# A change to a kernel

A Trainium2 kernel in raw Bass. Each change is traced through the code before it is run; then its result is given, and at the end why.

## The inputs

From the reference program:

~~~python
D_MODEL = 1024
BATCH = 1
SEQ = 512
DEPTH = 2
GRID_W = 64
CTX_LEN = 256
HEAD_DIM = 64
ROPE_THETA = 10000.0
Q_BLOCK = 128
MLA_HEADS = 8
MLA_Q_RANK = 256
MLA_KV_RANK = 128
MLA_NOPE = 64
MLA_ROPE = 32
MLA_V = 64
SWA_HEADS = 8
SWA_KV_HEADS = 2
SWA_GROUP = SWA_HEADS // SWA_KV_HEADS
WINDOW = 128
DIFF_HEADS = D_MODEL // (2 * HEAD_DIM)
D_FF = 2816
ALPHA = (2 * DEPTH) ** 0.25
BETA = (8 * DEPTH) ** -0.25
LN_EPS = 1e-5
RMS_EPS = 1e-6
NEG_INF = -1e30
N_EVEN = (DEPTH + 1) // 2
N_ODD = DEPTH // 2
EVEN_Q_SIZES = (MLA_Q_RANK, SWA_HEADS * HEAD_DIM)
EVEN_KV_SIZES = (MLA_KV_RANK, MLA_ROPE, SWA_KV_HEADS * HEAD_DIM, SWA_KV_HEADS * HEAD_DIM)
EVEN_Q_COLS = sum(EVEN_Q_SIZES)
EVEN_IN = EVEN_Q_COLS + sum(EVEN_KV_SIZES)
EVEN_OUT = MLA_HEADS * MLA_V + SWA_HEADS * HEAD_DIM
DIFF_QK_COLS = DIFF_HEADS * 2 * HEAD_DIM
ODD_IN = 3 * DIFF_QK_COLS
ODD_OUT = DIFF_HEADS * 2 * HEAD_DIM
DEPTH_2 = 1
SSM_WIDTH = D_MODEL // 2
SSM_GROUP = 16
SSM_STATE = 64
DT_MIN = 1e-3
def setup_inputs(seed=0):
    out = dict(first_inputs(seed))
    for name, value in second_inputs(seed + 1).items():
        if name != "x":
            out[name + "_2"] = value
    return out
def setup_inputs(seed=0):
    import zlib
    import numpy as np
    out = dict(_drawn_inputs(seed))
    spreads = {}
    factors = {'b_mod': 7.227,
     'ln1_g': 2.992,
     'ln1_b': 2.835,
     'ln2_g': 3.077,
     'ffn_conv_b': 8.0,
     'mla_q_norm': 8.0,
     'mla_w_qb': 5.814,
     'mla_kv_norm': 8.0,
     'swa_sink': 31.842,
     'diff_lam_q1': 8.0,
     'diff_lam_k1': 5.751,
     'diff_lam_q2': 38.0,
     'diff_lam_k2': 64.0,
     'diff_subln_g': 64.0,
     'mix_norm_g_2': 2.919,
     'ssm_lam_re_2': 200.0,
     'q_norm_g_2': 29.467,
     'k_norm_g_2': 30.691,
     'cmp_pe_2': 12.269,
     'ffn_norm_g_2': 13.573,
     'ln2_b': 4.091,
     'ssm_lam_im_2': 42.776,
     'ssm_b_re_2': 57.928,
     'ssm_b_im_2': 57.464,
     'ssm_c_re_2': 57.408,
     'ssm_c_im_2': 57.296,
     'ssm_log_dt_2': 44.368}
    for name, (base, spread) in spreads.items():
        noise = np.random.default_rng([zlib.crc32(name.encode()), seed]).standard_normal(out[name].shape)
        drawn = base * np.exp(spread * noise) if base else spread * noise
        out[name] = jnp.asarray(drawn.astype(out[name].dtype))
    for name, factor in factors.items():
        out[name] = (out[name] * factor).astype(out[name].dtype)
    return out
~~~

## The kernel

This version passes the check below. Parts that the changes do not touch are left out, as marked.

~~~python
import math
from contextlib import ExitStack
import numpy as np
import concourse.bass as bass
from concourse import mybir
F32 = mybir.dt.float32
F32R = mybir.dt.float32r
I32 = mybir.dt.int32
ALU = mybir.AluOpType
ACT = mybir.ActivationFunctionType
AX_X = mybir.AxisListType.X
P = 128
D = 1024
KD = D // P
S, L = 512, 256
# ... lines 16 to 19 left out
HD = 64
# ... lines 21 to 32 left out
NSA_H = 8
# ... lines 34 to 37 left out
HALF = 12
# ... lines 39 to 58 left out
def mod1_chunks(half, m, down=False):
    if down:
        step = HALF - 1 + m if half == 0 else None
    else:
        step = m - 1 if half == 0 else m - 1 + KD
    steps_ = MF - 1 + KD
    return range(0) if step is None or step < 0 else range(48 * step // steps_, 48 * (step + 1) // steps_)
IN2 = ([("u", m) for m in range(4)] + [("cb", m) for m in range(4)]
       + [(w, m) for m in range(4) for w in ("cc", "cx")]
# ... lines 68 to 75 stand in the diff
CHUNKS = S // STEP
TURNED_AT = {14: (3, 2), 15: (1,), 17: (0,)}
EARLY = 2 * KD
def mod_steps():
    steps, given = [], {0: EARLY, 1: 0}
    def step(where, layer, n):
# ... lines 82 to 84 left out
    for n in range(9):
        step(("even", n), 0, 1)
    for n in range(1, 24):
        step(("swa", n), 0, 1)
    for half, ms in halves():
        for down, tiles_ in ((False, ms), (True, range(KD if half == 0 else 0))):
            for m in tiles_:
                if mod1_chunks(half, m, down):
                    step(("ffn", half, down, m), 1, len(mod1_chunks(half, m, down)))
    step(("ffn", 1, True, 0), 1, 0)
# ... lines 95 to 102 left out
    for key in IN2:
# ... lines 104 to 122 left out
    at, out = 0, {}
# ... lines 124 to 129 left out
def build(nc, io, known):
# ... lines 131 to 136 left out
    with ExitStack() as ctx:
        def sb(name, shape, dt=F32):
            return ctx.enter_context(nc.sbuf_tensor(name, shape, dt))
        X = sb("X", [P, KD, T])
# ... lines 141 to 144 left out
        Y = sb("Y", [P, Y_N])
# ... lines 146 to 158 left out
        PSA = ctx.enter_context(nc.psum_tensor("PSA", [P, PS_RING, 1024], F32))
        PSF = PSA[:].rearrange("p a b -> p (a b)")
        PS = [PSA[:, i, :] for i in range(PS_RING)] + [PSF[:, 3584:4096], PSF[:, 3072:3584],
                                                       PSF[:, 512:1024], PSF[:, 1536:2048],
                                                       PSF[:, 2560:3072]]
        PAIR_T = PSF[:, 2048:3584]
        def const(name, rows=slice(0, P)):
            a, n = C_AT[name]
            return C[rows, a:a + n]
        def par(name, lo=0, n=None, rows=slice(0, P)):
            a, m = P_AT[name]
            return PR[rows, a + lo:a + lo + (m - lo if n is None else n)]
# ... lines 171 to 194 left out
        cmp_weights = sem("cmp_weights")
# ... lines 196 to 204 left out
        head_columns_set = sem("head_columns_set")
        head_squared = sem("head_squared")
        input_ready = sem("input_ready")
        kcmp_normed = sem("kcmp_normed")
# ... lines 209 to 237 left out
        psum_filled = [sem(f"psum_filled{i}") for i in range(len(PS))]
        psum_drained = [sem(f"psum_drained{i}") for i in range(len(PS))]
# ... lines 240 to 242 left out
        def one(name, key=None):
            given[name] = given.get(name, 0) + 1
            known[name, key] = given[name]
            return 1
        def value(name, key=None):
            return known.get((name, key), 1)
        def take(key, at=None):
            if at is None:
                given["jobs"] = given.get("jobs", -1) + 1
                at = given["jobs"] % PS_RING
            given["slot", at] = given.get(("slot", at), 0) + 1
            known["job", key] = (at, given["slot", at])
        def slot(key):
            return known.get(("job", key), (0, 1))[0]
        def turn(key):
            return known.get(("job", key), (0, 1))[1]
# ... lines 259 to 262 left out
        def w_last_job(key, *chunk):
            known["chunk", w_index[chunk]] = ("job", key)
# ... lines 265 to 284 left out
        def part(buf, at, *dims):
            n = int(np.prod(dims))
            v = buf[:, at:at + n]
            if len(dims) == 1:
                return v
            names = "abcd"[:len(dims)]
            return v.rearrange(f"p ({' '.join(names)}) -> p {' '.join(names)}",
                               **dict(zip(names, dims)))
# ... lines 293 to 316 left out
        MEANS = {T: part(Y, 16896, P), S: HTMP[:, 0, S:S + P]}
        ROOTS = {T: part(Y, 17024, P), S: HTMP[:, 0, S + P:T]}
        ROOTS2, MIX_SUM = HTMP[:, 1, S:S + P], HTMP[:, 1, S + P:T]
        SQUARES = {"ln1_0": (part(Y, 10240, KD, S), part(Y, 8192, KD, L)),
# ... lines 321 to 325 left out
        for m, at, rest in ((4, 0, 7680), (5, 2048, 8192), (6, 4096, 8704), (7, 10240, 17664)):
# ... lines 327 to 333 left out
        for chunk, buf, at in ((("up", 0, 1), YS, 12288), (("gate", 0, 2), YS, 14336),
                               (("diff_in", 3), YS, 10240), (("diff_in", 4), YS, 12288),
                               (("up", 1, 1), HS, 8192), (("gate", 1, 2), HS, 10240),
                               (("in2", "u", 3), YS, 0), (("in2", "cb", 0), YS, 2048),
                               (("up", 2, 1), YS, 16384), (("gate", 2, 2), YS, 12288)):
# ... lines 339 to 352 left out
        QN = part(Y, 0, 4, S)
# ... lines 354 to 357 left out
        XKV = part(Y, 5120, 2, 16, 32)
# ... lines 359 to 364 left out
        OBJ = [OB[:, j] for j in range(STEP - 1)] + [part(Y, 0, 2, SSM_T, 32)]
# ... lines 366 to 371 stand in the diff
        ETMP = part(C, spare + S, S)
# ... lines 373 to 375 left out
        HK = part(Y, 16128, 2, 32)
        KCS = part(Y, 16192, 64)
        KC = part(Y, 16256, 32)
        GT = part(Y, 16288, 4, 24)
        SSMW = part(Y, 16384, 4, SSM_T, 32)
        BB = SSMW[:, 0:2]
        BP = {3: BB, 2: part(H32, 8192, 2, SSM_T, 32), 1: part(H32, 9216, 2, SSM_T, 32)}
# ... lines 383 to 386 left out
        NP = [part(Y, at, 1024) for at in (8192, 9216, 10240, 14848)]
        NPT = (part(Y, 11264, 1024), part(Y, 13824, 1024))
        PC = part(Y, 12288, 4, 8, 16)
        PCT = part(Y, 12800, S)
        VC = part(Y, 13312, 8, HD)
# ... lines 392 to 526 left out
        def _(pe):
            def mm(out, lhsT, rhs, first, last):
                return pe.matmul(out, lhsT, rhs, start=first, stop=last)
# ... lines 530 to 684 left out
            def column_sums(key, what, r, ks):
                lo, n, _ = norm_ranges(key)[r]
                q = n // 4
                for k in ks:
                    if k == 0:
                        fixed((key, what, r), 5)
                    if what == "mean":
                        tile_ = made_by(key, r, k)
                        pe.wait_ge(psum_drained[slot(tile_)], turn(tile_))
                        src = X[:, k, lo:lo + n]
                    else:
                        pe.wait_ge(squared, value("squared", (key, r, k)))
                        src = SQUARES[key][r][:, k, :]
# ... lines 698 to 709 left out
            def spread(key, what, r):
# ... lines 711 to 713 left out
                if what == "mean":
                    pe.wait_ge(psum_drained[5], turn((key, "mean", r)))
                    src = MEANS[whole(key)]
                elif what == "inverse":
                    pe.wait_ge(inverted, value("inverted", (key, r)))
                    src = ROOTS[whole(key)]
                else:
                    pe.wait_ge(second_inverted, value("second_inverted", (key, r)))
                    src = ROOTS2
# ... lines 723 to 726 left out
            def two_passes(key, run, first, then):
# ... lines 728 to 730 left out
                for m in ms:
                    run(m, 0, None)
                    if m == ms[0]:
                        pe.wait_ge(psum_drained[3], given["slot", 3])
                        if key == "ln2_1":
                            fixed(("mix_constant",), 4)
                            pe.wait_ge(mix_sums, value("mix_sums", "constant"))
                            mm(PS[4][:, 0:1], const("m1024"), eps[:, 2:3], True, True).then_inc(psum_filled[4], 1)
# ... lines 739 to 761 left out
            def rotate(key, src, name="rot64", rows=slice(0, P)):
# ... lines 763 to 766 left out
                mm(ps[rows, 0:S], const(name, rows), src, True, True).then_inc(psum_filled[slot((key, "rot"))], 1)
            def pair_attention(units, score, values):
# ... lines 769 to 782 left out
                def transposes(u, n):
# ... lines 784 to 788 left out
                    for t in range(2):
                        pe.wait_ge(psum_drained[slot((u, "scores", t))], turn((u, "scores", t)))
                        rows = pair_rows(u, n, t)
# ... lines 792 to 795 left out
                def output(u, n):
# ... lines 797 to 810 left out
                    inverse = pair_stat(n)[2]
# ... lines 812 to 1117 left out
            def chunk_inputs(q):
                keys = [("bu", q, h) for h in range(2)]
# ... lines 1120 to 1125 left out
                for ri in range(2):
                    for j in range(STEP):
                        for r in range(4):
                            key, rows = keys[r // 2], slice(32 * r, 32 * r + 32)
# ... lines 1130 to 1134 left out
            def lag_kernels():
# ... lines 1136 to 1140 left out
                for later in range(2):
                    if later:
                        pe.wait_ge(observed, value("observed", 2))
                    for q in range(4):
                        for ri in range(2):
                            for r in range(4):
                                i, rows = 4 * q + r, slice(32 * r, 32 * r + 32)
# ... lines 1148 to 1151 left out
                                else:
                                    ins = mm(half[:, q // 2, :], BB[:, ri, i, :], SSMW[:, 2 + ri, i, :],
                                             ri == 0, ri == 1)
                ins.then_inc(psum_filled[slot(key)], 1)
            def read_out(q):
                key = ("y", q)
                pe.wait_ge(kernels_ready, value("kernels_ready"))
                take(key)
# ... lines 1160 to 1162 left out
                for l in range(STEP):
                    mm(ps[:, :, l:STEP], lag_kernel(l, q), u[:, :, 0:STEP - l], l == 0, False)
                pe.wait_ge(observed, value("observed", 3))
                pe.wait_ge(states_ready, value("states_ready", q))
                for j in range(STEP):
                    for ri in range(2):
                        for r in range(4):
                            ins = mm(ps[32 * r:32 * r + 32, 1:CHUNKS, j], OBJ[j][:, ri, 4 * q + r, :],
                                     XB[q % 2][:, ri, r * CHUNKS:(r + 1) * CHUNKS - 1],
                                     False, j == STEP - 1 and ri == 1)
# ... lines 1173 to 1201 stand in the diff
                    pe.wait_ge(psum_drained[slot(key)], turn(key) - 1)
                pe.wait_ge(head_columns_set, value("head_columns_set"))
                for j in jobs:
                    pe.wait_ge(qk_squared, value("qk_squared", QK_JOBS[j]))
                for q in range(4):
                    for g, j in enumerate(jobs):
                        ins = mm(PS[slot(key)][32 * g:32 * g + 32, 0:P], PICK[:, 30 - 2 * q:62 - 2 * q],
                                 QSQ[:, j % 4, q * P:(q + 1) * P], q == 0, q == 3)
                ins.then_inc(psum_filled[slot(key)], 1)
            def norm_spread(which, jobs, ats):
                pe.wait_ge(head_inverse_ready, value("head_inverse_ready", which))
                for at in ats:
                    key = ("inverse", which, at)
                    take(key, at)
                    if turn(key) > 1:
# ... lines 1217 to 1223 stand in the diff
                            out = PS[at][:, (g % 2) * S + q * P:(g % 2) * S + q * P + P]
                            for h in range(2):
                                c = 32 * g + 2 * q + h
                                ins = mm(out[HD * h:HD * h + HD, :],
                                         const("ident", rows)[:, c:c + 1].broadcast_to((32, HD)),
                                         HEAD_ROOTS[rows, which, :], True, True)
                    ins.then_inc(psum_filled[at], 1)
# ... lines 1231 to 1259 stand in the diff
                pe.wait_ge(cmp_weights, value("cmp_weights"))
                take(key, 5)
# ... lines 1262 to 1264 left out
                for i in range(4):
                    ins = pe.transpose(ps[:, i * P:(i + 1) * P],
                                       PC[:, i, :, :].rearrange("p a b -> p (a b)"), const("ident"))
                ins.then_inc(psum_filled[slot(key)], 1)
            def values_and_gates(between):
# ... lines 1270 to 1279 stand in the diff
                    w = parts(chunk, VG_N)
                    for t in range(4):
                        key = ("vg_out", t // 2)
                        for k in range(3 if c < 2 else 2):
                            x = [HS2[:, a, 3 * c + k, t * P:(t + 1) * P] for a in range(2)]
                            at = (t % 2) * S
                            ins = products(PS[slot(key)][:, at:at + VG_N], x, (w[:, 0, k], w[:, 1, k]),
# ... lines 1287 to 1292 stand in the diff
                    else:
                        w_last_job(("vg_out", 1), *chunk)
# ... lines 1295 to 1304 stand in the diff
                if n % 4 == 3 and n < 12:
                    chunk_inputs(n // 4 + 1)
                if n == 3:
# ... lines 1308 to 1325 stand in the diff
                key = (u, "scores")
                if n < 2:
                    keys = ("inverse", 1, 0)
                    pe.wait_ge(psum_drained[slot(keys)], turn(keys))
                take(key, n % 2)
                if turn(key) > 1:
                    pe.wait_ge(psum_drained[slot(key)], turn(key) - 1)
                for t in range(2):
                    r = slice(HD * t, HD * t + HD)
                    ins = mm(PS[slot(key)][:, t * S:t * S + nsa_width(u)], QN[r, p, i * P:(i + 1) * P],
                             (KSL, KWN)[b][r, 0:nsa_width(u)], True, True)
                ins.then_inc(psum_filled[slot(key)], 1)
            def nsa_turn(u, n):
                key, i = (u, "turned"), u[2]
                take(key, 2)
# ... lines 1341 to 1343 left out
                for t in range(2):
                    for c in range(i + 1):
                        at = (t * (i + 1) + c) * P
                        ins = pe.transpose(PS[slot(key)][:, at:at + P],
                                           NP[n % 4][:, t * S + c * P:t * S + c * P + P], const("ident"))
                ins.then_inc(psum_filled[slot(key)], 1)
            def nsa_output(u, n):
                _, p, i, b = u
                key = ("nsa_out", p)
                if i == b == 0:
                    take(key, 4 + p % 2)
                    if turn(key) > 1:
                        pe.wait_ge(psum_drained[slot(key)], turn(key) - 1)
                outs = [PS[slot(key)][HD * t:HD * t + HD, i * P:(i + 1) * P] for t in range(2)]
                if b == 0:
                    for t in range(2):
                        mm(outs[t], VC[:, 2 * p + t, :], PCT[:, i * P:(i + 1) * P], True, False)
                pe.wait_ge(psum_drained[slot((u, "turned"))], turn((u, "turned")))
                for c in range(i + 1):
                    for t in range(2):
                        at = (t * (i + 1) + c) * P
                        ins = mm(outs[t], (VSL, VWN)[b][:, c, t * HD:(t + 1) * HD],
                                 NPT[n % 2][:, at:at + P], False, b == 1 and c == i)
                if i == 3 and b:
                    ins.then_inc(psum_filled[slot(key)], 1)
# ... lines 1369 to 1375 stand in the diff
                if n == 4:
# ... lines 1377 to 1401 left out
        def _(act):
            def link(ins):
                n = steps["act_step"] = steps["act_step"] + 1
                ins.then_inc(act_step, 1)
                act.wait_ge(act_step, n)
            def copy_out(key, dst, rows=slice(0, P), lo=0, n=T, scale=1.0, func=ACT.Copy):
                act.wait_ge(psum_filled[slot(key)], turn(key))
                ps = PS[slot(key)]
                act.activation(dst, ps[rows, lo:lo + n], func, scale=scale).then_inc(psum_drained[slot(key)], 1)
            def root(key, dst, n, which, scale=1.0, rows=slice(0, P)):
                act.wait_ge(psum_filled[slot(key)], turn(key))
                ps = PS[slot(key)]
                act.activation(dst, ps[rows, 0:n], ACT.Sqrt, bias=eps[rows, which:which + 1],
                               scale=scale).then_inc(psum_drained[slot(key)], 1)
# ... lines 1416 to 1430 left out
            def round_input(key, k, src, dst):
                act.wait_ge(input_made, value("input_made", (key, k)))
                act.activation(dst, src, ACT.Copy).then_inc(input_rounded, one("input_rounded", (key, k)))
            def norm_of(key):
# ... lines 1435 to 1463 left out
                def spread_inverse(r):
                    act.wait_ge(psum_drained[5 if r else 4], turn((key, "spread", "inverse", r)))
# ... lines 1466 to 1566 left out
            def feed_forward(f, n):
                for half, ms in halves():
# ... lines 1569 to 1572 left out
                    for m in ms:
# ... lines 1574 to 1578 left out
                        if f < 2:
                            act.activation(gc, ps[:, 0:n], ACT.Identity,
                                           scale=par("conv_w", f * 66 + 22 + m, 1),
                                           bias=par("conv_b", f * 22 + m, 1)).then_inc(gate_begun, one("gate_begun", (f, m)))
# ... lines 1583 to 1727 left out
            def in2(key):
# ... lines 1729 to 1737 left out
                elif what == "q2":
                    if m == 0:
                        act.wait_ge(psum_filled[slot(("y", 3))], turn(("y", 3)))
                    copy_out(key, QN[:, m, :], n=S)
                elif what in ("ksel", "kwin"):
                    copy_out(key, {"ksel": KSL, "kwin": KWN}[what], n=S)
                more_weights(("in2",) + key)
            def keep_kernels():
# ... lines 1746 to 1748 left out
                for r in range(4):
                    rows = slice(32 * r, 32 * r + 32)
                    ins = act.activation(later[rows, :, :, 32 * r:32 * r + 32], ps[rows], ACT.Copy)
                ins.then_inc(psum_drained[slot(("lags",))], 1)
            def values_and_gates():
                for j in range(2):
                    key = ("vg_out", j)
                    act.wait_ge(psum_filled[slot(key)], turn(key))
                    ps = PS[slot(key)][:].rearrange("p (t c) -> p t c", t=2)
                    act.activation(VSL[:, 2 * j:2 * j + 2, :], ps[:, :, 0:P], ACT.Copy)
# ... lines 1759 to 1777 stand in the diff
                act.activation(QSQ[:, j % 4, :], QN[:, m, :] if what == "q2" else {"ksel": KSL, "kwin": KWN}[what],
                               ACT.Square).then_inc(qk_squared, one("qk_squared", QK_JOBS[j]))
            def keep_compressed():
                act.wait_ge(psum_filled[slot(("kcmp",))], turn(("kcmp",)))
                ps = PS[slot(("kcmp",))]
                act.activation(KCS[:, 0:32], ps[:, 0:32], ACT.Square).then_inc(kcmp_squared, one("kcmp_squared"))
                copy_out(("kcmp",), KC, n=32)
            for key in IN2[:4]:
# ... lines 1786 to 1796 stand in the diff
                if 16 <= n < 19:
                    square_of(n - 15)
                if n == 3:
                    keep_kernels()
# ... lines 1801 to 1817 stand in the diff
                    key, w = (u, "turned"), nsa_width(u)
# ... lines 1819 to 1856 left out
        def _(pool):
            def link(ins):
                n = steps["pool_step"] = steps["pool_step"] + 1
                ins.then_inc(pool_step, 1)
                pool.wait_ge(pool_step, n)
# ... lines 1862 to 1882 left out
            pool.tensor_copy(KM[64:96, :, :], KR[64:96, :].unsqueeze(1).broadcast_to((32, MLA_H, T))).then_inc(shared_key_spread, one("shared_key_spread"))
# ... lines 1884 to 1906 left out
        def _(dve):
            def link(ins):
                n = steps["dve_step"] = steps["dve_step"] + 1
                ins.then_inc(dve_step, 1)
                dve.wait_ge(dve_step, n)
            tt, ts, stt = dve.tensor_tensor, dve.tensor_scalar, dve.scalar_tensor_tensor
            def early_sums(q):
                key = ("early", q, "sums")
                dve.wait_ge(psum_filled[slot(key)], turn(key))
                tt(MOD[:, 0, 0:16, :].rearrange("p (h c) s -> p h c s", h=2)[:, :, 2 * q:2 * q + 2, :],
                   PS[slot(key)][:, 0:8].rearrange("p (h c s) -> p h c s", h=2, c=2),
                   par("b_mod", 0, 16).rearrange("p (h c) -> p h c", h=2)[:, :, 2 * q:2 * q + 2].unsqueeze(3)
                   .broadcast_to((P, 2, 2, 2)), ALU.add).then_inc(psum_drained[slot(key)], 1)
# ... lines 1920 to 1965 left out
            def rope(key, dst, rows=slice(0, P), tab="64", tmp=None):
# ... lines 1967 to 1971 left out
                tt(tmp[rows], ps[rows, 0:S], sin, ALU.mult).then_inc(psum_drained[slot((key, "rot"))], 1)
                link(tt(dst, dst, cos, ALU.mult))
                tt(dst, dst, tmp[rows], ALU.add).then_inc(rope_done, one("rope_done", key))
# ... lines 1975 to 2002 left out
            def norm_of(key, gate, after=None):
# ... lines 2004 to 2037 left out
                def inverse(r):
                    q = ranges[r][1] // 4
                    root = ROOTS[n_all][:, 0:q]
                    dve.wait_ge(psum_drained[5], turn((key, "var", r)))
                    dve.reciprocal(root, root).then_inc(inverted, one("inverted", (key, r)))
# ... lines 2043 to 2048 left out
                    stt(total, PS[8][:, q:2 * q], 2.0, total, ALU.mult, ALU.add).then_inc(psum_drained[8], 1)
                    dve.wait_ge(psum_drained[8], turn((key, "mix", r)))
                    tt(total, total, root, ALU.mult).then_inc(mix_sums, one("mix_sums", r))
# ... lines 2052 to 2054 left out
                def norm(r, k):
                    lo, n, _ = ranges[r]
                    x, ps = X[:, k, lo:lo + n], PS[spread_at(r)][:, 0:n]
                    if k == 0:
                        dve.wait_ge(psum_filled[spread_at(r)], turn((key, "spread", "inverse", r)))
# ... lines 2060 to 2145 left out
            def pair_attention(units, first_tile):
# ... lines 2147 to 2157 left out
                for n in range(len(units) + 3):
# ... lines 2159 to 2184 left out
                    if 1 <= n <= len(units):
# ... lines 2186 to 2188 left out
                        _, sums, inverse = pair_stat(n - 1)
                        dve.reciprocal(inverse, sums).then_inc(sums_inverted, one("sums_inverted", u))
# ... lines 2191 to 2274 left out
            def next_inputs(j):
                src, dst = BP[j + 1], BP[j]
# ... lines 2277 to 2358 left out
            dve.tensor_reduce(stat[:, 32:34], Y[:, 18432:18560].rearrange("p (a c) -> p a c", a=2),
                                     AX_X, ALU.add).then_inc(lambda_logs, one("lambda_logs"))
# ... lines 2361 to 2373 left out
            for n in range(11):
# ... lines 2375 to 2392 left out
                if n == 9:
                    dve.wait_ge(psum_drained[slot(("kva_ms",))], turn(("kva_ms",)))
                    link(dve.reciprocal(RST[:, 1, :], RST[:, 1, :]))
                    stt(KVA, KVA, par("kv_norm"), RST[:, 1, :], ALU.mult, ALU.mult).then_inc(low_rank_normed, one("low_rank_normed", 1))
# ... lines 2397 to 2426 left out
            for n in range(len(units) + 6):
# ... lines 2428 to 2445 left out
                if 1 <= n <= len(units):
# ... lines 2447 to 2449 left out
                    _, s0, s1, inverse, ratio = diff_stat(n - 1)
# ... lines 2451 to 2453 left out
                    stt(p0, p1, ratio, p0, ALU.mult, ALU.add).then_inc(rows_normalised, one("rows_normalised", u))
# ... lines 2455 to 2476 left out
            dve.tensor_reduce(eps[:, 2:3], LN_SCALE[:, :, 1], AX_X, ALU.add)                .then_inc(mix_sums, one("mix_sums", "constant"))
            feed_forward(1, LAT)
            norm_of("ln2_1", lambda m, s: MOD[:, 1, 40 + m, s:s + 1])
            def in2(key):
# ... lines 2481 to 2486 left out
                elif what in ("kc", "vc"):
                    which = {"kc": 0, "vc": 1}[what]
                    dve.wait_ge(psum_filled[slot(key)], turn(key))
                    ps = PS[slot(key)]
                    for half in range(2):
                        rows = slice(64 * half, 64 * half + 64)
                        pe_ = par("pe", 16 * which, 16, rows).unsqueeze(2).broadcast_to((64, 16, 16))
                        for g in range(2):
                            of = slice(64 * g, 64 * g + 64)
                            src = ps[of, 0:S].rearrange("p (b j s) -> p j b s", b=16, s=2)[:, :, :, half]
# ... lines 2497 to 2569 left out
            def spread_values():
                dve.wait_ge(psum_filled[slot(("vcmp",))], turn(("vcmp",)))
                ps = PS[slot(("vcmp",))]
                tt(VC, ps[:, 0:HD].unsqueeze(1).broadcast_to((P, NSA_H, HD)),
                   const("head_rows").unsqueeze(2).broadcast_to((P, NSA_H, HD)), ALU.mult)\
                    .then_inc(psum_drained[slot(("vcmp",))], 1)
            def norm_heads(j):
                what, m = QK_JOBS[j]
                buf, gain = {"q2": (QN[:, m, :], stat[:, 38:39]), "ksel": (KSL, par("kn", 1, 1)),
                             "kwin": (KWN, par("kn", 2, 1))}[what]
                key = ("inverse", j // 4, j % 4 // 2)
                dve.wait_ge(psum_filled[slot(key)], turn(key))
                ins = stt(buf, buf, gain, PS[slot(key)][:, (j % 2) * S:(j % 2 + 1) * S], ALU.mult, ALU.mult)
                if j % 2:
                    ins.then_inc(psum_drained[slot(key)], 1)
            def invert_roots(which):
                key, roots = ((("q_ms",), HEAD_ROOTS[:, 0, :]), (("k_ms",), HEAD_ROOTS[0:64, 1, :]))[which]
                dve.wait_ge(psum_drained[slot(key)], turn(key))
                dve.reciprocal(roots, roots).then_inc(head_inverse_ready, one("head_inverse_ready", which))
            link(ts(stat[:, 38:39], par("qn"), HD ** -0.5, None, ALU.mult))
            def add_skip():
                dve.wait_ge(psum_drained[slot(("lags",))], turn(("lags",)))
                for q in range(4):
                    ins = stt(lag_kernel(0, q), const("ident"), par("ssm_d", q, 1), lag_kernel(0, q),
                              ALU.mult, ALU.add)
                ins.then_inc(kernels_ready, one("kernels_ready"))
            for n, key in enumerate(IN2_TILES):
                if n % 4 == 0 and n < 16:
                    chunk_states(n // 4)
                if n < STEP:
# ... lines 2600 to 2645 stand in the diff
                if n < len(NSA_UNITS):
                    u = NSA_UNITS[n]
                    key, w = (u, "scores"), nsa_width(u)
                    dve.wait_ge(psum_filled[slot(key)], turn(key))
                    both = PS[slot(key)].rearrange("p (t c) -> p t c", t=2)
                    diagonal = both[:, :, w - P:w]
# ... lines 2652 to 2657 stand in the diff
                    w = nsa_width(u)
                    _, sums, inverse = nsa_stat(n - 2)
                    dve.wait_ge(psum_drained[slot((u, "scores"))], turn((u, "scores")))
                    gates = GT[:, i, 6 * p:6 * p + 6].rearrange("p (t b) -> p t b", b=3)[:, :, 1 + b]
                    link(dve.reciprocal(inverse, sums))
                    link(tt(inverse, inverse, gates, ALU.mult))
                    for t in range(2):
                        rows = NP[(n - 2) % 4][:, t * S:t * S + w]
                        ins = ts(rows, rows, inverse[:, t:t + 1], None, ALU.mult)
# ... lines 2667 to 2673 left out
            for n, (src, dst) in enumerate(((U, US), (CX, CXS))):
# ... lines 2675 to 2723 left out
    def cols(w, at, n=P):
# ... lines 2725 to 2791 left out
    for n, key in enumerate(plan):
# ... lines 2793 to 2795 left out
def pack_params(i):
    def states(v):
        return v.reshape(SSM_T, P).T
    def rows(v, n=1):
        return np.broadcast_to(v.reshape(1, -1), (P, v.size))
    cols = {
# ... lines 2802 to 2816 left out
        "kn": np.tile(i["k_norm_g_2"][0].T, (2, 1)),
# ... lines 2818 to 2886 left out
~~~

## The check

Each version is built for the chip and then run in the instruction-level simulator with its race detector on. The run must end, and the outputs must be finite and agree with the reference within bounds. A version can fail by a data race, a semaphore race, a deadlock, NaN or inf, wrong values, a read of memory that it has not written, or a refusal by the build. The simulator fills memory that was never written with NaN and refuses most reads of bytes that still belong to an earlier tile.

## Change 1, to the kernel above

~~~diff
--- before.py
+++ after.py
@@ -68,8 +68,8 @@
        + [("kc", 0), ("vc", 0)] + [("q2", m) for m in (2, 3, 0, 1)] + [("ksel", 0), ("kwin", 0)]
        + [("vg", c) for c in range(3)])
 IN2_TILES = IN2[4:24]
-HIDDEN_STEP = 14
-CMP_AT = [(IN2_TILES[HIDDEN_STEP + n // 2], ("cmp1", n // 4, n % 4)) for n in range(8)] + [(("ksel", 0), ("cmp2",))]
+HIDDEN_AFTER = (13, 14, 14, 15, 15, 16, 16, 17)
+CMP_AT = [(IN2_TILES[n], ("cmp1", c // 4, c % 4)) for c, n in enumerate(HIDDEN_AFTER)] + [(("kwin", 0), ("cmp2",))]
 QK_JOBS = IN2[18:24]
 HEAD_OF = [p + 4 * t for p in range(4) for t in range(2)]
 STEP = 4
@@ -366,6 +366,9 @@
         QSQ = part(Y, 8192, 4, S)
         HEAD_ROOTS = part(Y, 10240, 2, P)
         PICK = part(Y, 20480, 64)
+        FOLD = part(Y, 20544, 32)
+        KCD = part(Y, 20576, 32)
+        HSUM = part(Y, 14848, 2, 2 * P)
         ZT = part(Y, 4096, 2, S)
         spare = C_AT["cos64"][0]
         SM = part(C, spare, 32, SSM_T)
@@ -1173,29 +1176,36 @@
                 ins.then_inc(psum_filled[slot(key)], 1)
             HIDDEN_AT = ((4, 6), (7, 8))
             def hidden(which, part_):
-                keys = [("hidden", which, m) for m in range(2)]
+                key = ("hidden_parts", which)
                 if part_ == 0:
-                    key = (("kc", "vc")[which], 0)
-                    pe.wait_ge(psum_drained[slot(key)], turn(key))
+                    source = (("kc", "vc")[which], 0)
+                    pe.wait_ge(psum_drained[slot(source)], turn(source))
                     for h in range(2):
                         pe.wait_ge(psum_drained[slot(("bu", 3, h))], turn(("bu", 3, h)))
-                    for key, at in zip(keys, HIDDEN_AT[which]):
-                        take(key, at)
-                        if turn(key) > 1:
-                            pe.wait_ge(psum_drained[slot(key)], turn(key) - 1)
+                    take(key, (4, 7)[which])
+                    if turn(key) > 1:
+                        pe.wait_ge(psum_drained[slot(key)], turn(key) - 1)
                 chunk = ("cmp1", which, part_)
                 pe.wait_ge(weights_landed[w_slot(*chunk)], w_turn(*chunk))
                 w = W[:, w_slot(*chunk), :].rearrange("p (j c) -> p j c", c=256)
-                for m, key in enumerate(keys):
-                    for j in range(4):
-                        ins = mm(PS[slot(key)][:, 0:32], w[:, j, m * P:(m + 1) * P], XKV[:, which, 4 * part_ + j, :],
-                                 part_ == j == 0, part_ == j == 3)
-                    if part_ == 3:
-                        ins.then_inc(psum_filled[slot(key)], 1)
+                for j in range(4):
+                    ins = mm(PS[slot(key)][32 * j:32 * j + 32, 0:256], XKV[:, which, 4 * part_ + j, :], w[:, j, :],
+                             part_ == 0, part_ == 3)
                 if part_ < 3:
                     ins.then_inc(weights_used, last_use(*chunk))
                 else:
-                    w_last_job(keys[1], *chunk)
+                    ins.then_inc(psum_filled[slot(key)], 1)
+                    w_last_job(key, *chunk)
+            def hidden_sums(which):
+                key, parts_key = ("hidden", which), ("hidden_parts", which)
+                pe.wait_ge(head_columns_set, value("head_columns_set"))
+                pe.wait_ge(psum_drained[slot(parts_key)], turn(parts_key))
+                take(key, (6, 8)[which])
+                if turn(key) > 1:
+                    pe.wait_ge(psum_drained[slot(key)], turn(key) - 1)
+                for m in range(2):
+                    ins = mm(PS[slot(key)][:, 32 * m:32 * m + 32], HSUM[:, which, m * P:(m + 1) * P], FOLD, True, True)
+                ins.then_inc(psum_filled[slot(key)], 1)
             def norm_sums(key, jobs, at):
                 take(key, at)
                 if turn(key) > 1:
@@ -1217,7 +1227,7 @@
                         pe.wait_ge(psum_drained[at], turn(key) - 1)
                 for a, at in enumerate(ats):
                     if a:
-                        pe.wait_ge(psum_drained[slot(("k_ms",))], turn(("k_ms",)))
+                        pe.wait_ge(psum_drained[slot(("kcmp_ms",))], turn(("kcmp_ms",)))
                     for q in range(4):
                         for g in (2 * a, 2 * a + 1):
                             rows = slice(32 * g, 32 * g + 32)
@@ -1231,29 +1241,30 @@
             def compressed_keys():
                 pe.wait_ge(weights_landed[w_slot("cmp2")], w_turn("cmp2"))
                 wk = W[:, w_slot("cmp2"), 0:256].rearrange("p (k c) -> p k c", k=2)
-                for m in range(2):
-                    pe.wait_ge(psum_drained[slot(("hidden", 0, m))], turn(("hidden", 0, m)))
+                pe.wait_ge(psum_drained[slot(("hidden", 0))], turn(("hidden", 0)))
                 project(("kcmp",), lambda k: wk[:, k, :], 2, lambda k, lo, n: HK[:, k, :], ((0, 32, 0),), at=7)
             def compressed_values():
                 wv = W[:, w_slot("cmp2"), 256:384].rearrange("p (k c) -> p k c", k=2)
-                for m in range(2):
-                    pe.wait_ge(psum_drained[slot(("hidden", 1, m))], turn(("hidden", 1, m)))
+                pe.wait_ge(psum_drained[slot(("hidden", 1))], turn(("hidden", 1)))
                 project(("vcmp",), lambda k: HID[:, k, :], 2, lambda k, lo, n: wv[:, k, :], ((0, HD, 0),), at=8)
                 w_last_job(("vcmp",), "cmp2")
-            def compressed_scores():
+            def compressed_dots():
                 pe.wait_ge(kcmp_normed, value("kcmp_normed"))
-                key = ("cmp_scores",)
+                key = ("cmp_dots",)
                 take(key, 1)
                 if turn(key) > 1:
                     pe.wait_ge(psum_drained[slot(key)], turn(key) - 1)
-                ps = PS[slot(key)]
-                for h in range(NSA_H):
-                    g = h % 2
-                    r = slice(HD * g, HD * g + HD)
-                    for i in range(4):
-                        at = g * S + (i * 4 + h // 2) * 16
-                        ins = mm(ps[:, at:at + 16],
-                                 QN[r, h // 2, i * P:(i + 1) * P], KC[r, g * 16:(g + 1) * 16], True, True)
+                for p in range(4):
+                    ins = mm(PS[slot(key)][32 * p:32 * p + 32, 0:S], KCD, QN[:, p, :], True, True)
+                ins.then_inc(psum_filled[slot(key)], 1)
+            def compressed_scores():
+                dots, key = ("cmp_dots",), ("cmp_scores",)
+                pe.wait_ge(psum_drained[slot(dots)], turn(dots))
+                take(key, 7)
+                if turn(key) > 1:
+                    pe.wait_ge(psum_drained[slot(key)], turn(key) - 1)
+                for i in range(4):
+                    ins = pe.transpose(PS[slot(key)][:, i * P:(i + 1) * P], PCT[:, i * P:(i + 1) * P], const("ident"))
                 ins.then_inc(psum_filled[slot(key)], 1)
             def compressed_turned():
                 key = ("cmp_turned",)
@@ -1270,10 +1281,6 @@
                 for j in range(2):
                     take(("vg_out", j), 2 + j)
                     pe.wait_ge(psum_drained[slot(("vg_out", j))], turn(("vg_out", j)) - 1)
-                for which in range(2):
-                    for m in range(2):
-                        key = ("hidden", which, m)
-                        pe.wait_ge(psum_drained[slot(key)], turn(key))
                 for c in range(3):
                     chunk = ("in2", "vg", c)
                     pe.wait_ge(weights_split, s_index[chunk] + 1)
@@ -1287,6 +1294,8 @@
                                            c + k == 0, c == 2 and k == 1)
                         if c == 2 and t % 2:
                             ins.then_inc(psum_filled[slot(key)], 1)
+                        if c == 1 and t == 1:
+                            compressed_scores()
                     if c < 2:
                         ins.then_inc(weights_used, last_use(*chunk))
                         between(c)
@@ -1295,10 +1304,9 @@
             def between_values(c):
                 if c == 0:
                     norm_sums(("k_ms",), (4, 5), 7)
-                    norm_spread(0, range(4), (0, 1))
+                    compressed_dots()
                 else:
                     norm_spread(1, (4, 5), (0,))
-                    compressed_scores()
             chunk_inputs(0)
             for n, key in enumerate(IN2_TILES):
                 tile(key, ("in2",) + key, HS2, LAT)
@@ -1308,18 +1316,20 @@
                     lag_kernels()
                 if n % 4 == 0 and 4 <= n <= 16:
                     read_out(n // 4 - 1)
-                if HIDDEN_STEP <= n < HIDDEN_STEP + 4:
-                    for step in (2 * (n - HIDDEN_STEP), 2 * (n - HIDDEN_STEP) + 1):
-                        hidden(step // 4, step % 4)
-                if n == 19:
+                for c, after in enumerate(HIDDEN_AFTER):
+                    if after == n:
+                        hidden(c // 4, c % 4)
+                if n == 17:
+                    hidden_sums(0)
+                if n == 18:
+                    hidden_sums(1)
+                    compressed_keys()
                     norm_sums(("q_ms",), range(4), 6)
-                if n == 18:
-                    compressed_keys()
-                    compressed_values()
+            compressed_values()
             pe.wait_ge(kcmp_squared, value("kcmp_squared"))
             project(("kcmp_ms",), lambda k: const("m64"), 1, lambda k, lo, n: KCS[:, 0:32], ((0, 32, 0),), at=7)
+            norm_spread(0, range(4), (0, 1))
             given["jobs"] = 4 * (given["jobs"] // 4) + 3
-            pe.wait_ge(psum_drained[slot(("vcmp",))], turn(("vcmp",)))
             values_and_gates(between_values)
             def nsa_scores(u, n):
                 _, p, i, b = u
@@ -1369,7 +1379,7 @@
             for n in range(len(NSA_UNITS) + 4):
                 if n < len(NSA_UNITS):
                     nsa_scores(NSA_UNITS[n], n)
-                if n == 1:
+                if n == 2:
                     for key in (("vg_out", 0), ("vg_out", 1)):
                         pe.wait_ge(psum_drained[slot(key)], turn(key))
                     compressed_turned()
@@ -1759,19 +1769,20 @@
                     act.activation(VWN[:, 2 * j:2 * j + 2, :], ps[:, :, P:2 * P], ACT.Copy)
                     act.activation(GT[:, 2 * j:2 * j + 2, :], ps[:, :, 2 * P:VG_N], ACT.Sigmoid)\
                         .then_inc(psum_drained[slot(key)], 1)
+            def keep_parts(which):
+                copy_out(("hidden_parts", which), HSUM[:, which, :], n=2 * P)
             def hidden_keys():
+                copy_out(("hidden", 0), HK.rearrange("p m c -> p (m c)"), n=64, func=ACT.Gelu_apprx_tanh)
+            def hidden_values():
+                key = ("hidden", 1)
+                act.wait_ge(psum_filled[slot(key)], turn(key))
                 for m in range(2):
-                    copy_out(("hidden", 0, m), HK[:, m, :], n=32, func=ACT.Gelu_apprx_tanh)
-            def hidden_values():
-                for m in range(2):
-                    key = ("hidden", 1, m)
-                    act.wait_ge(psum_filled[slot(key)], turn(key))
-                    src = PS[slot(key)][:, 0:32].rearrange("p (g c) -> p g c", g=2)
+                    src = PS[slot(key)][:, 32 * m:32 * m + 32].rearrange("p (g c) -> p g c", g=2)
                     dst = HID[:, m, :].rearrange("p (h g c) -> p h g c", g=2, c=16)
                     for g in range(2):
                         ins = act.activation(dst[:, :, g, :], src[:, g, :].unsqueeze(1).broadcast_to((P, 4, 16)),
                                              ACT.Gelu_apprx_tanh)
-                    ins.then_inc(psum_drained[slot(key)], 1)
+                ins.then_inc(psum_drained[slot(key)], 1)
             def square_of(j):
                 what, m = QK_JOBS[j]
                 act.wait_ge(psum_drained[slot((what, m))], turn((what, m)))
@@ -1786,11 +1797,14 @@
                 in2(key)
             for n, key in enumerate(IN2_TILES):
                 if n == 16:
+                    keep_parts(0)
+                if n == 18:
                     hidden_keys()
-                if n == 18:
+                    keep_parts(1)
+                if n == 19:
                     hidden_values()
-                if n == 19:
                     keep_compressed()
+                    root(("q_ms",), HEAD_ROOTS[:, 0, :], P, 1)
                 in2(key)
                 if n == 16:
                     square_of(0)
@@ -1801,17 +1815,17 @@
                 if n % 4 == 0 and 4 <= n <= 16:
                     q = n // 4 - 1
                     copy_out(("y", q), U[:, q, :], n=S, func=ACT.Gelu_apprx_tanh)
-            root(("q_ms",), HEAD_ROOTS[:, 0, :], P, 1)
+            root(("kcmp_ms",), KCS[:, 32:64], 32, 1)
             square_of(4)
             square_of(5)
-            root(("kcmp_ms",), KCS[:, 32:64], 32, 1)
             root(("k_ms",), HEAD_ROOTS[0:64, 1, :], P, 1, rows=slice(0, 64))
+            copy_out(("cmp_dots",), PCT, n=S)
             act.wait_ge(cmp_shifted, value("cmp_shifted"))
             flat = PC[:].rearrange("p a b c -> p (a b c)")
             act.activation(flat, flat, ACT.Exp).then_inc(cmp_exped, one("cmp_exped"))
             values_and_gates()
             for n in range(len(NSA_UNITS) + 5):
-                if n == 2:
+                if n == 3:
                     copy_out(("cmp_turned",), PCT, n=S)
                 if 3 <= n < len(NSA_UNITS) + 3:
                     u = NSA_UNITS[n - 3]
@@ -2600,46 +2614,55 @@
                     observe(n)
                 if n in (6, 10):
                     chunk_phasors(n // 4 + 1)
-                if n == 19:
-                    spread_values()
                 if n == 16:
+                    dve.memset(KCD, 0.0)
                     link(dve.memset(PICK, 0.0))
                     dve.memset(PICK[0:HD, 30:31], 1.0 / HD)
-                    dve.memset(PICK[HD:P, 31:32], 1.0 / HD).then_inc(head_columns_set, one("head_columns_set"))
+                    dve.memset(PICK[HD:P, 31:32], 1.0 / HD)
+                    dve.tensor_reduce(FOLD, const("ident").rearrange("p (g c) -> p c g", g=4), AX_X, ALU.add)\
+                        .then_inc(head_columns_set, one("head_columns_set"))
+                if n == 19:
+                    invert_roots(0)
                 in2(key)
                 if n == 3:
                     add_skip()
-            invert_roots(0)
             dve.wait_ge(psum_drained[slot(("kcmp_ms",))], turn(("kcmp_ms",)))
             link(dve.reciprocal(KCS[:, 32:64], KCS[:, 32:64]))
-            stt(KC, KC, par("kn", 0, 1), KCS[:, 32:64], ALU.mult, ALU.mult).then_inc(kcmp_normed, one("kcmp_normed"))
+            for g in range(2):
+                rows, cols_ = slice(HD * g, HD * g + HD), slice(16 * g, 16 * g + 16)
+                ins = stt(KCD[rows, cols_], KC[rows, cols_], par("kn", 0, 1, rows), KCS[rows, 32 + 16 * g:48 + 16 * g],
+                          ALU.mult, ALU.mult)
+            ins.then_inc(kcmp_normed, one("kcmp_normed"))
+            for j in range(4):
+                norm_heads(j)
+            spread_values()
             invert_roots(1)
-            for j in range(6):
-                norm_heads(j)
             dve.wait_ge(psum_filled[slot(("cmp_scores",))], turn(("cmp_scores",)))
             ps = PS[slot(("cmp_scores",))]
             mask = const("cmp_mask").rearrange("p (a c) -> p a c", a=4)
-            for odd in range(2):
-                ins = tt(PC[:, :, odd::2, :],
-                         ps[:, odd * S:odd * S + 256].rearrange("p (i h c) -> p i h c", i=4, c=16),
-                         mask.unsqueeze(2).broadcast_to((P, 4, 4, 16)), ALU.add)
-            ins.then_inc(psum_drained[slot(("cmp_scores",))], 1)
+            tt(PC, ps[:, 0:S].rearrange("p (i h c) -> p i h c", i=4, c=16),
+               mask.unsqueeze(2).broadcast_to((P, 4, NSA_H, 16)), ALU.add)\
+                .then_inc(psum_drained[slot(("cmp_scores",))], 1)
             dve.wait_ge(psum_drained[slot(("cmp_scores",))], turn(("cmp_scores",)))
             rows_ = PC[:].rearrange("p a b c -> p (a b) c")
             mx = stat[:, 64:96]
             link(dve.tensor_reduce(mx, rows_, AX_X, ALU.max))
             link(ts(mx, mx, NEG / 10, None, ALU.max))
             tt(rows_, rows_, mx.unsqueeze(2).broadcast_to((P, 32, 16)), ALU.subtract).then_inc(cmp_shifted, one("cmp_shifted"))
+            for j in (4, 5):
+                norm_heads(j)
             dve.wait_ge(cmp_exped, value("cmp_exped"))
             link(dve.tensor_reduce(mx, rows_, AX_X, ALU.add))
             link(ts(mx, mx, 1e-30, None, ALU.max))
             link(dve.reciprocal(mx, mx))
-            for j in range(2):
-                dve.wait_ge(psum_drained[slot(("vg_out", j))], turn(("vg_out", j)))
-            g0 = GT[:].rearrange("p i (h b) -> p i h b", b=3)[:, :, :, 0]
-            m4 = mx.rearrange("p (i h) -> p i h", i=4)
-            link(tt(m4, m4, g0, ALU.mult))
-            tt(rows_, rows_, mx.unsqueeze(2).broadcast_to((P, 32, 16)), ALU.mult).then_inc(cmp_weights, one("cmp_weights"))
+            def gate_compressed():
+                for j in range(2):
+                    dve.wait_ge(psum_drained[slot(("vg_out", j))], turn(("vg_out", j)))
+                g0 = GT[:].rearrange("p i (h b) -> p i h b", b=3)[:, :, :, 0]
+                m4 = mx.rearrange("p (i h) -> p i h", i=4)
+                link(tt(m4, m4, g0, ALU.mult))
+                tt(rows_, rows_, mx.unsqueeze(2).broadcast_to((P, 32, 16)), ALU.mult)\
+                    .then_inc(cmp_weights, one("cmp_weights"))
             for n in range(len(NSA_UNITS) + 6):
                 if n in (6, 8, 10):
                     more_weights(("in2", "vg", (n - 6) // 2))
@@ -2652,6 +2675,8 @@
                     link(tt(diagonal, diagonal, const("after").unsqueeze(1).broadcast_to((P, 2, P)), ALU.add))
                     dve.tensor_reduce(nsa_stat(n)[0], both[:, :, 0:w], AX_X, ALU.max, negate=True)\
                         .then_inc(row_max, one("row_max", u))
+                if n == 1:
+                    gate_compressed()
                 if 2 <= n < len(NSA_UNITS) + 2:
                     u = NSA_UNITS[n - 2]
                     _, p, i, b = u
~~~

### Trace

**Step 1. The diff in order.**
- Constants: eight `cmp1` chunks move to tiles 13..17; `cmp2` is keyed to `kwin`.
- Buffers: `FOLD` Y 20544..20576, `KCD` 20576..20608, `HSUM` 14848..15360.
- `hidden`: four 32-partition products into slot 4 or 7. `hidden_sums` folds them into slot 6 or 8.
- `norm_spread`: for `a`=1 it waits on `kcmp_ms`, not `k_ms`.
- Compressed part: `kcmp` slot 7, `vcmp` slot 8, new `cmp_dots` slot 1, `cmp_scores` transposed into slot 7.
- `values_and_gates` on PE: the waits on `hidden` go; `compressed_scores()` runs at c=1, t=1.
- `between_values`: `k_ms` then `cmp_dots` at 0; `norm_spread(1)` at 1.
- PE main loop: `hidden_sums` at 17 and 18, `q_ms` at 18; `compressed_values`, `kcmp_ms`, `norm_spread(0)` after the loop; the wait on `vcmp` goes.
- `compressed_turned` and its copy move one unit later.
- ACT: `keep_parts`, reordered roots, `cmp_dots` copy.
- DVE: memsets, `FOLD`, earlier `invert_roots(0)`, `KCD`, `spread_values` after `norm_heads(0..3)`, `gate_compressed` at n=1.

**Step 2. Banks.** The ring has four slots of 1024 fp32, so slot 0 is banks 0,1; slot 1 is 2,3; slot 2 is 4,5; slot 3 is 6,7. The short slots are 4 = bank 7 (3584), 5 = bank 6, 6 = bank 1 (512), 7 = bank 3 (1536), 8 = bank 5 (2560). Each slot index has its own semaphore pair, so a wait on slot 2 need not cover slot 8, although they share bank 5.

**Step 3. Hidden products.** Tiles: 12 `kc`, 13 `vc`, 14..17 `q2`, 18 `ksel`, 19 `kwin`. The first call, `hidden(0, 0)`, follows tile 13 and waits for `kc` drained and both `("bu", 3, h)`, which were issued at n=11. `hidden(1, 0)` follows tile 15; `vc` was issued at 13. For j=0..3 the output is partitions 32j..32j+31, columns 0..255, `start` only in part 0. Do the four starts erase one another? On trn2 the zero region is bank × written quadrant, as the Trainium skill states under PSUM, so each j clears only its own quadrant. The last part, (1,3), follows tile 17.

**Step 4. Fold and possible deadlock.** `hidden_sums(0)` after tile 17 needs `head_columns_set` (DVE n=16) and `keep_parts(0)` (ACT n=16), which needs (0,3), issued after tile 15. `hidden_sums(1)` after tile 18 needs `keep_parts(1)`, ACT n=18 before `in2`, which needs (1,3) after tile 17 and `hidden_keys`, filled at 17. `q_ms` needs squares 0..3; ACT makes square 3 at n=18 after `in2`, with tile 18 already issued. No cycle appears. `FOLD` sums the four 32-column groups of the identity, giving 1 where p mod 32 equals the column; `HSUM` is [128,128] stationary. The sum is right. The extent of Y and the weight-load order for `cmp2` lie in omitted lines.

**Step 5. `kcmp` and `norm_spread(0)`.** `kcmp` reuses slot 7 after `hidden_sums(1)` waited for its parts to be drained. `norm_spread(0)` writes slot 0 (banks 0,1) after `head_inverse_ready`, which follows the ACT root of `q_ms` in bank 1. For a=1 it writes slot 1; bank 3 held `kcmp_ms`, and `psum_drained[slot(("kcmp_ms",))]` closes that. Job 3 ends in `PS[1][:, S:2*S]`, that is bank 3, all partitions.

**Step 6. Who reads `vcmp` before bank 5 is reused?** PE issues `compressed_values()`: output [128, 0:64] at slot 8, bank 5, columns 0..63. The reader is DVE `spread_values`, which now comes after
`for j in range(4): norm_heads(j)`.
PE goes on to `kcmp_ms`, `norm_spread(0)` and `values_and_gates`. The first trip, c=0, has t=0 at `PS[2][:, 0:VG_N]` and t=1 at `at = (t % 2) * S`, so `PS[2][:, 512:512+VG_N]`, bank 5 from column 0, with start true at k=0. That overwrites the `vcmp` columns.

Waits between: `kcmp_squared` (ACT); `psum_drained[7]` at `turn - 1` for `kcmp` (ACT copy); `head_inverse_ready` for 0 (DVE n=19, before `spread_values`); `kcmp_ms` drained (ACT root); `psum_drained[0]` and `[1]` for the previous ring jobs; `psum_drained[2]` and `[3]` at `turn - 1`, tiles or `y` rather than slot 8; then `weights_split`. The old line
`pe.wait_ge(psum_drained[slot(("vcmp",))], turn(("vcmp",)))`
stood exactly here and is removed. Who raises `weights_split` is in omitted lines; nothing printed ties it to `spread_values`.

The order is also unfavourable in time. DVE can start `norm_heads(2)` only once slot 1 is filled, the last thing PE does before the vg products, and it must finish jobs 2 and 3 before reading bank 5.

**Step 7. `k_ms` against the spread of job 3.** `between(0)` calls `norm_sums(("k_ms",), (4, 5), 7)`. It writes `PS[7][0:64, 0:128]`, bank 3, columns 0..127. Those bytes hold the job 3 spread that `norm_heads(3)` reads. Its waits are `psum_drained[7]` at turn-1 (`kcmp_ms`), `head_columns_set`, and `qk_squared` for jobs 4 and 5. The squares run on ACT and wait only for the `ksel` and `kwin` copies. The wait that would cover it, `psum_drained[1]` for `("inverse", 0, 1)`, is inside `compressed_dots()`, issued after `k_ms`. In the old order `k_ms` came first and the spread waited on it. This is a second unordered PE write against a DVE read.

**Step 8. Remaining places.** `cmp_dots` waits for slot 1 and `kcmp_normed`; its four outputs are 32-partition blocks, column 16g+c from `KCD`, so the transpose gives order (h, c) with h = 2p+g, matching `PC`. The zero halves of `KCD` come from the memset at n=16. `compressed_scores` waits for `cmp_dots` drained and for slot 7 after `k_ms`. `nsa_scores` n=1 reuses bank 3; it waits on `("inverse", 1, 0)`, drained by `norm_heads(5)` after the `cmp_scores` read. `gate_compressed` at DVE n=1 needs both `vg_out` copies and precedes DVE n=2; PE needs it before `compressed_turned` at n=2, after issuing scores 0..2. Score 2 needs score 0 drained, which ACT does in its n=3 trip, after `copy_out(("cmp_turned",), PCT, n=S)`, if that drain sits in the trip for `NSA_UNITS[n - 3]`. Those lines are omitted, so this stays open.

**Step 9. Weighing.** Steps 6 and 7 each leave a PE write and a DVE read of the same PSUM bytes with no printed wait between them. The first met is bank 5 in the c=0 vg products; bank 3 follows. Wrong `VC` values could follow too, but the race detector should report first. Step 8's open question comes later than both. The forecast is a data race.

Verdict before the run: it fails with a data race (chance of passing: 6 in 100).

### Result

The version failed with a data race.

~~~text
PsumBankConflict: PSUM bank conflict (core 0): DVE READ(PSA) and the earlier PE WRITE(PSA) both use PSUM bank 5, partitions 0-31, and nothing orders them: the earlier instruction is PE instruction #11447 and engine DVE is only synchronized with PE instructions through #11429.
Prior Instruction I-14140 :  PE Matmult out=[dt.float32@PSA_set+2560:[[4096, 128], [1, 280]]] in=[dt.float32r@WS_set+2608:[[6144, 128], [1, 280]], dt.float32r@HS_49_set+5248:[[12288, 128], [1, 128]]] start_tensor_calc=False stop_tensor_calc=False tile_size=(128, 128) tile_position=(0, 0) 
Current Instruction I-25020 : DVE TensorTensor wait:S[psum_filled8]>=4 out=[dt.float32@Y_set+13312:[[20736, 128], [1, 512]]] in=[dt.float32@PSA_set+2560:[[4096, 128], [0, 8], [1, 64]], dt.float32@C_set+1633:[[1897, 128], [1, 8], [0, 64]]] op=AluOpType.mult  update:S[psum_drained8]++1
~~~

## Trying a fix

Step 6 found it: PE #11447 is the vg product at PSA+2560 (280 columns), the DVE TensorTensor is `spread_values` reading `vcmp` in bank 5, and #11429 is as far as DVE is ordered. Step 7's `k_ms` write over job 3's spread is mended too.

~~~diff
--- before.py
+++ after.py
@@ -1304,4 +1304,5 @@
             def between_values(c):
                 if c == 0:
+                    pe.wait_ge(psum_drained[slot(("inverse", 0, 1))], turn(("inverse", 0, 1)))
                     norm_sums(("k_ms",), (4, 5), 7)
                     compressed_dots()
@@ -1331,4 +1332,5 @@
             norm_spread(0, range(4), (0, 1))
             given["jobs"] = 4 * (given["jobs"] // 4) + 3
+            pe.wait_ge(psum_drained[slot(("vcmp",))], turn(("vcmp",)))
             values_and_gates(between_values)
             def nsa_scores(u, n):
~~~

The wait on `vcmp` holds the vg products until `spread_values` has read bank 5; the wait on `("inverse", 0, 1)` holds `k_ms` until `norm_heads(3)` has read bank 3. Neither should deadlock: both reads need only `norm_spread(0)`, `kcmp_ms` and earlier work, all issued before the waits. The open risks are the left-out lines: the drain of score 0 against the moved `compressed_turned`, and earlier uses of the new places in Y. A pass is likelier than not. Chance of passing: 77 in 100.

The patched version passed the check.

The run passed with both waits, in the simulator and not on a chip. By the code, the wait on `vcmp`, the lower one in the diff, cures the reported race. The wait on `("inverse", 0, 1)` adds no order: `norm_heads(3)` precedes `spread_values()` on DVE, so the `vcmp` wait already covers `k_ms`; no run tested either alone. PE now holds the vg products behind four `norm_heads`, which the kernel before the change did not: there `spread_values()` came before them. Calling `spread_values()` before that loop would free the wait from those four, though `k_ms` would then need its own.

## Why change 1 failed

The rule is the Trainium skill's, in its PSUM page: two engines in one bank and quadrant must be kept apart, whichever slot name each uses. Before the change, PE's wait on the drain of `vcmp` protected these lines. A chip could be harmed: the accesses can collide, and the first product can overwrite `vcmp` before `VC` is made.

The trace in hindsight. Step 6 decided it. By the printed waits, Step 7's race was in the failing version too; the run did not report it, and who raises `weights_split` is left out.

Step 8 left open whether ACT drains score 0 in its n=3 trip, after the `cmp_turned` copy; it does not. The printed branch for `NSA_UNITS[n - 3]` has `key, w = (u, "turned")`, and the patched version keeps this order and ran. PE waits for score 0's drain in `nsa_scores` for unit 2, before it issues `compressed_turned()`, so that drain comes before ACT's copy. The run settles that doubt, and also those on the size of Y and the `cmp2` load.

To carry over. When a change moves a PSUM reader later or deletes a wait, list every slot name that aliases the bank and check that the next access by another engine to the same bank and quadrant is ordered after the reader, by a chain of waits that starts at the reader or at a later compute instruction or drain of its engine (not at a trailing nop); a wait on the overlapping slot's semaphore alone need not cover it.
